# A change to a kernel

A Trainium2 kernel in Tile. Each change is traced through the code before it is run; then its result is given, and at the end why.

## The inputs

From the reference program:

~~~python
D_MODEL = 2048
BATCH = 1
SEQ = 256
DEPTH = 1
MIX_WIDTH = D_MODEL
HEAD_DIM = 128
ATTN_WIDTH = MIX_WIDTH // 2
ATTN_HEADS = ATTN_WIDTH // HEAD_DIM
POOL_WIDTH = MIX_WIDTH - ATTN_WIDTH
POOL_WINDOWS = (2, 4, 8, 16)
POOL_GROUPS = len(POOL_WINDOWS)
POOL_GROUP_WIDTH = POOL_WIDTH // POOL_GROUPS
IN_WIDTH = 3 * ATTN_WIDTH + POOL_WIDTH
MOBA_BLOCK = 256
MOBA_TOPK = 3
Q_CHUNK = 64
REL_BUCKETS = 32
REL_MAX_DIST = 1024
D_FF = 256 * ((8 * D_MODEL // 3 + 255) // 256)
CONV_WIDTH = 3
EPS = 1e-6
NEG = -1e30
kernel_name = 'hybrid_moba_pool_convffn'
_drawn_inputs = setup_inputs
def setup_inputs(seed: int = 0) -> dict:
    key = jax.random.key(seed)
    ks = jax.random.split(key, 16)
    f32 = jnp.float32
    nrm = lambda k, shape, s: jax.random.normal(k, shape, f32) * s
    return {
        'x': nrm(ks[0], (BATCH, SEQ, D_MODEL), 1.0),
        'attn_norm_g': 1.0 + nrm(ks[1], (DEPTH, D_MODEL), 0.02),
        'w_in': nrm(ks[2], (DEPTH, D_MODEL, IN_WIDTH), D_MODEL ** -0.5),
        'q_norm_g': 1.0 + nrm(ks[3], (DEPTH, HEAD_DIM), 0.02),
        'k_norm_g': 1.0 + nrm(ks[4], (DEPTH, HEAD_DIM), 0.02),
        'rel_bias': nrm(ks[5], (ATTN_HEADS, REL_BUCKETS), 0.5),
        'pool_w': nrm(ks[6], (DEPTH, POOL_GROUPS, POOL_GROUP_WIDTH, POOL_GROUP_WIDTH), POOL_GROUP_WIDTH ** -0.5),
        'pool_scale': 1.0 + nrm(ks[7], (DEPTH, POOL_WIDTH), 0.1),
        'w_out': nrm(ks[8], (DEPTH, MIX_WIDTH, D_MODEL), MIX_WIDTH ** -0.5),
        'ffn_norm_g': 1.0 + nrm(ks[9], (DEPTH, D_MODEL), 0.02),
        'w_up': nrm(ks[10], (DEPTH, D_MODEL, 2 * D_FF), D_MODEL ** -0.5),
        'conv_w': nrm(ks[11], (DEPTH, CONV_WIDTH, 2 * D_FF), CONV_WIDTH ** -0.5),
        'conv_b': nrm(ks[12], (DEPTH, 2 * D_FF), 0.01),
        'w_down': nrm(ks[13], (DEPTH, D_FF, D_MODEL), D_FF ** -0.5),
    }
def setup_inputs(seed=0):
    import zlib
    import numpy as np
    out = dict(_drawn_inputs(seed))
    spreads = {}
    factors = {'attn_norm_g': 4.403, 'q_norm_g': 8.0, 'k_norm_g': 8.0, 'ffn_norm_g': 4.177, 'conv_b': 8.0}
    for name, (base, spread) in spreads.items():
        noise = np.random.default_rng([zlib.crc32(name.encode()), seed]).standard_normal(out[name].shape)
        drawn = base * np.exp(spread * noise) if base else spread * noise
        out[name] = __import__('jax').numpy.asarray(drawn.astype(out[name].dtype))
    for name, factor in factors.items():
        out[name] = (out[name] * factor).astype(out[name].dtype)
    return out
~~~

## The kernel

This version passes the check below. Parts that the changes do not touch are left out, as marked.

~~~python
from contextlib import ExitStack
import numpy as np
import concourse.bass as bass
import concourse.tile as tile
from concourse import mybir
from concourse._compat import with_exitstack
F32 = mybir.dt.float32
F32R = mybir.dt.float32r
AF = mybir.ActivationFunctionType
OP = mybir.AluOpType
AX = mybir.AxisListType
P = 128
D = 2048
S = 256
NT = S // P
HD = 128
NH = 8
KT = D // P
DFF = 5632
NF = DFF // P
WINDOWS = (2, 4, 8, 16)
EPS = 1e-6
NEG = -1e30
L = 384
CH = 2048
HALF = CH // 2
AHEAD = 5
FROM = 36
AFTER_DOWN = (97, 145)
RAWS = 4
C_FFN, C_PS, C_QG, C_KG, C_CW, C_CB = 0, 16, 24, 25, 26, 26 + 3 * 2 * NF
NPAR = C_CB + 2 * NF
OK = (0, 4, 12, 8)
WOFF = ((32, 32), (16, 36))
THIRDS = ((0, 8), (8, 16), (16, 22))
SEVEN = 2 * (((1, 2, 3, 4, 5, 6), (1, 2, 3, 4, 5, 6, 7)),) + (((0, 1, 2, 3, 4), (0, 1, 2, 3)),)
EARLY = (37, 38, 40, 42, 44)
PLACES = ((2, 2.5, 3, 3.5, 4, 4.5, 5, 6, 6.5), (0, 0.5, 1, 1.5, 2, 2.5, 3, 4, 4.5, 5, 6, 6.5), (0, 0.5, 1, 1.5, 2, 2.5, 3, 3.5, 4))
def out_order(blocks, pools):
    a, b, *rest = blocks
    return [a[0], a[1], pools[0], b[0], pools[1], b[1], *a[2:], *b[2:]] + [h for c in rest for h in c]
def down_order(size, sevens, nb):
    return [*sevens, *(j for j in range(size) if j not in sevens)] if nb else list(range(size))
def plan():
    rows = [(k, i) for i, k in enumerate(24 * ["tok"] + 25 * ["feat"])]
    makes, t = list(EARLY), 0
    for (g0, g1), sevens, places in zip(THIRDS, SEVEN, PLACES):
        c = rows[-1][1] + 1
        makes += [len(rows) + 4 * int(p) + (5 if p % 1 else 2) for p in places]
        rows += [("feat", c + i) for i in range(4 * (g1 - g0))]
        c = rows[-1][1] + 1
        for nb in range(2):
            for i, j in enumerate(down_order(g1 - g0, sevens[nb], nb)):
                seven = j in sevens[nb]
                if seven:
                    rows.append(("sum", t))
                    t += 1
                rows.append(("rest" if seven else "tok", c + nb * (g1 - g0) + i))
    assert len(makes) == t, (len(makes), t)
    return rows, makes
def bucket(n):
    if n < 16:
        return n
    k = 0
    while n ** 16 >= 16 ** 16 * 64 ** (k + 1):
        k += 1
    return min(16 + k, 31)
@with_exitstack
def layer(ctx: ExitStack, tc: tile.TileContext, xT, wts, mix, par, rel_d, ident_d, icnt_d, out):
    nc = tc.nc
    ctx.enter_context(tc.manual_schedule())
    keep = ctx.enter_context(tc.tile_pool(name="keep", bufs=1))
    wpool = ctx.enter_context(tc.tile_pool(name="wpool", bufs=3))
    mm = ctx.enter_context(tc.tile_pool(name="mm", bufs=2, space=bass.MemoryType.PSUM))
    sm = ctx.enter_context(tc.tile_pool(name="sm", bufs=2, space=bass.MemoryType.PSUM))
    dram = ctx.enter_context(tc.tile_pool(name="dram", bufs=1, space=bass.MemoryType.DRAM))
    ectx = ExitStack()
    early = ectx.enter_context(tc.tile_pool(name="early", bufs=1))
    def acc(name):
        return mm.tile([P, 2, 512], F32, name=name, tag="acc")
    def aux(name):
        return mm.tile([P, 512], F32, name=name, tag="aux", bufs=2)
    def small(name):
        return sm.tile([P, 512], F32, name=name, tag="small")
    pv = keep.tile([P, NPAR], F32, name="pv")
    def col(c):
        return pv[:, c:c + 1]
    raws, wparts = {}, {}
    rows, makes = plan()
    mixed = [dram.tile([P, CH], F32, name=f"mixed{i}", tag=f"mixed{i}") for i in range(len(makes))]
    order = [r for c in range(len(rows)) for r in [c] + [("make", i) for i, m in enumerate(makes) if m == c]][4:]
    def width(c):
        return 1536 if rows[c][0] == "rest" else CH
    late, free, place = {}, [f"raw{i}" for i in range(RAWS)], {}
    def raw_tile(c):
        tag = place[c] = free.pop(0)
        pool = wpool if tag != f"raw{RAWS}" else late["pool"]
        return pool.tile([P, CH], F32, name="raw", tag=tag, bufs=1)
    def load(c, lo=0, n=None, queue=None):
        if c not in raws:
            raws[c] = raw_tile(c)
        if isinstance(c, tuple):
            src, n = mix[c[1]], CH
        else:
            kind, i = rows[c]
            src, n = (mixed if kind == "sum" else wts)[i], n or width(c)
        s = slice(lo, lo + n)
        (queue or nc.sync).dma_start(raws[c][:, s], src[:, s])
    def split_piece(c, lo, n):
        if c not in wparts:
            wparts[c] = high_tile(c), low_tile(c)
        wh, wl = (w[:, lo:lo + n] for w in wparts[c])
        w = raws[c][:, lo:lo + n]
        nc.scalar.activation(wh, w, AF.Copy)
        nc.vector.tensor_tensor(wl, w, wh.bitcast(F32), op=OP.subtract)
    def high_tile(c):
        o = WOFF[rows[c][0] == "feat"][0]
        return wpool.tile([P, CH + 64], F32R, name="wh", tag="wh", bufs=4)[:, o:o + CH]
    def low_tile(c):
        o = WOFF[rows[c][0] == "feat"][1]
        return wpool.tile([P, CH + 64], F32R, name="wl", tag="wl")[:, o:o + CH]
    def split_half(u):
        split_piece(u // 2, (u % 2) * HALF, HALF)
        if u % 2:
            release(u // 2)
    def split(c):
        split_piece(c, 0, CH)
        release(c)
    def high(c):
        wparts[c] = w, = (high_tile(c)[:, :width(c)],)
        nc.scalar.activation(w, raws[c][:, :width(c)], AF.Copy)
    def low(c):
        wh, = wparts[c]
        wl = low_tile(c)[:, :width(c)]
        nc.vector.tensor_tensor(wl, raws[c][:, :width(c)], wh.bitcast(F32), op=OP.subtract)
        wparts[c] = wh, wl
        release(c)
    def make(i):
        r = raws.pop(("make", i))
        t3, t2, t4 = (r[:, k * 512:(k + 1) * 512] for k in (0, 2, 3))
        nc.vector.tensor_tensor(r[:, :1024], r[:, :1024], r[:, 512:1536], op=OP.add)
        nc.vector.tensor_tensor(t2, t3, t2, op=OP.add)
        nc.vector.tensor_tensor(t4, t2, t4, op=OP.add)
        nc.sync.dma_start(mixed[i], r)
        later(2, lambda: refill(("make", i)))
    def half(u):
        c, k = where[u]
        parts = wparts.pop(c) if k else wparts[c]
        return tuple(w[:, k * HALF:(k + 1) * HALF] for w in parts)
    def release(c):
        raws.pop(c)
        refill(c)
    def refill(c):
        free.append(place.pop(c))
        load_next()
    def load_next():
        if order:
            c = order.pop(0)
            if not isinstance(c, tuple) and c < KT // 2:
                load_xT(2 * c, 2 * c + 2)
            load(c)
    def val_half(u, ps):
        ks = (u,) if u < KT - 2 else (KT - 2, KT - 1)
        parts = [half(k) for k in ks] if u < KT - 1 else st.pop("val")
        if u == KT - 2:
            st["val"] = parts
        if u == 0:
            (wh, wl), = parts
            for lo, n in FIRST:
                b, ws = lo // 512, slice(lo, lo + n)
                for a, w in ((0, wh), (1, wh), (0, wl)):
                    for t in range(NT):
                        nc.tensor.matmul(ps[b][:, t, lo % 512:lo % 512 + n], xh[:, 0, a, t * P:(t + 1) * P], w[:, ws],
                                         start=(a == 0 and w is wh and lo % 512 == 0), stop=False,
                                         skip_group_check=True)
            return
        for b in (0, 1) if u < KT - 2 else (u - KT + 2,):
            for k, (wh, wl) in zip(ks, parts):
                for t in range(NT):
                    ws, ts = slice(b * 512, (b + 1) * 512), slice(t * P, (t + 1) * P)
                    for n, (a, w) in enumerate(((0, wh), (0, wl), (1, wh))):
                        nc.tensor.matmul(ps[b][:, t, :], xh[:, k, a, ts], w[:, ws], start=False,
                                         stop=(k == KT - 1 and n == 2), skip_group_check=True)
    def tok_half(u, act, k0, ps, first, last):
        wh, wl = half(u)
        for k in range(2):
            for t in range(NT):
                ws, ts = slice(k * 512, (k + 1) * 512), slice(t * P, (t + 1) * P)
                for n, (a, w) in enumerate(((0, wh), (0, wl), (1, wh))):
                    nc.tensor.matmul(ps[:, t, :], act[:, k0 + k, a, ts], w[:, ws],
                                     start=(first and k == 0 and n == 0),
                                     stop=(last and k == 1 and n == 2))
    def feat_mm(ps, wh, wl, act, ks, first, last):
# ... lines 194 to 203 left out
    def feat_sum(ps, wh, wl, act, ks, first, last):
        for n, (ws, k) in enumerate(ks):
            for i, (w, a) in enumerate(((wh, 0), (wh, 1), (wl, 0))):
                nc.tensor.matmul(ps, w[:, ws], act[:, k, a, :], start=(first and n == 0 and i == 0),
                                 stop=(last and n == len(ks) - 1 and i == 2))
    def feat_half(u, act, k0, ps, first, last, mm=feat_mm):
        wh, wl = half(u)
        for m in range(2):
            mm(ps[m], wh, wl, act,
               [(slice(k * 256 + m * P, k * 256 + (m + 1) * P), k0 + k) for k in range(4)],
               "apart" if first and m == 0 and rows[where[u][0]][1] in AFTER_DOWN else first, last)
    xh = keep.tile([P, KT, 2, S], F32R, name="xh", tag="h")
    xboth = keep.tile([P, KT + 2 * KT * S], F32, name="xboth", tag="c")
    xin = xboth[:, KT:KT + KT * S].rearrange("p (k t) -> p k t", t=S)
    xsq = xboth[:, KT + KT * S:].rearrange("p (a n) -> p a n", a=4)
    ident = keep.tile([P, P], F32, name="ident")
    ones = keep.tile([P, P], F32, name="ones")
    def load_xT(k0, k1, queue=None):
        c = slice(KT + k0 * S if k0 else 0, KT + k1 * S)
        (queue or nc.sync).dma_start(xboth[:, c], xT[:, c])
    def x_split(k0, k1):
        for k in range(k0, k1):
            g = xboth[:, k:k + 1]
            nc.scalar.activation(xh[:, k, 0, :], xin[:, k, :], AF.Copy, scale=g)
            nc.vector.scalar_tensor_tensor(xh[:, k, 1, :], xin[:, k, :], g,
                                           xh[:, k, 0, :].bitcast(F32), op0=OP.mult, op1=OP.subtract)
    nc.vector.memset(ones, 1.0)
    PAD = 16
    rel = early.tile([NH, 32], F32, name="rel")
    rsb = early.tile([NH, L], F32, name="rsb", tag="e", bufs=3)
    icnt = early.tile([P, 4, 16], F32, name="icnt")
    v = early.tile([P, NT, NH * HD], F32, name="v")
    pa = [early.tile([P, 2, PAD + S], F32, name=f"pa{i}") for i in range(3)]
# ... lines 237 to 239 left out
    ps = small("ps_start")
    for _ in range(8):
        nc.tensor.matmul(ps[:, :P], ones, ones, start=True, stop=True)
    def x_first():
        hi, lo = xh[:, 0, 0, :], xh[:, 0, 1, :]
        nc.vector.tensor_scalar(hi, xin[:, 0, :], xboth[:, :1], None, op0=OP.mult)
        nc.vector.scalar_tensor_tensor(lo, xin[:, 0, :], xboth[:, :1], hi.bitcast(F32), op0=OP.mult, op1=OP.subtract)
    FIRST = ((0, 256), (256, 256), (512, 512))
# ... lines 248 to 275 left out
    band = dram.tile([NH, 32, L], F32, name="band")
    def load_consts():
        nc.sync.dma_start(pv, par)
        nc.sync.dma_start(rel, rel_d)
        nc.sync.dma_start(ident, ident_d)
    def load_late():
        nc.sync.dma_start(icnt, icnt_d)
    def bias_rows():
        nc.gpsimd.tensor_copy(rsb[:, S - 16:S], rel[:, 16:])
        ns = [bucket(n) for n in range(S)]
        for b in range(16, ns[-1] + 1):
            n0 = ns.index(b)
            n1 = n0 + ns.count(b)
            nc.gpsimd.tensor_copy(rsb[:, S - n1:S - n0], rel[:, 31 - b:32 - b].to_broadcast([NH, n1 - n0]))
        nc.gpsimd.dma_start(band, rsb[:, None, :].to_broadcast([NH, 32, L]))
    def bias_tile(h0, queue):
        t = early.tile([P, 4, S], F32, name="T", tag="T")
        for q in range(0, P, 32):
            src = bass.AP(tensor=band.tensor, offset=band.offset + h0 * 32 * L + P - 1 - q,
                          ap=[[L - 1, 32], [32 * L, 4], [1, S]])
            queue.dma_start(t[q:q + 32], src)
        return t
    def rsqrt(dst, t, n, pool, tag):
        s, r = tag if isinstance(tag, tuple) else (pool.tile([P, n], F32, name="rs" + i, tag=tag + i)
                                                   for i in ("_s", "_r"))
        nc.scalar.activation(s, t, AF.Ln)
        nc.scalar.activation(r, s, AF.Exp, scale=-0.5)
        nc.vector.tensor_tensor(s, r, r, op=OP.mult)
        nc.vector.scalar_tensor_tensor(s, s, -0.5, t, op0=OP.mult, op1=OP.mult)
        nc.vector.scalar_tensor_tensor(dst, s, 1.5, r, op0=OP.add, op1=OP.mult)
    def mean_sq(dst, ps):
        nc.vector.tensor_scalar(dst, ps, 1.0 / D, EPS, op0=OP.mult, op1=OP.add)
    def row_scale(dst, sq, pool):
        ps = small("ps_row")
        nc.tensor.matmul(ps[:, :S], ones, sq, start=True, stop=True)
        t = pool.tile([P, S], F32, name="trow", tag="trow")
        mean_sq(t, ps[:, :S])
        rsqrt(dst, t, S, pool, "w")
        return t
    st = {}
    qs = keep.tile([P, 1], F32, name="qs")
    e1 = keep.tile([P, NT], F32, name="e1")
    rrow = keep.tile([P, S], F32, name="rrow", tag="rrow")
    def square(a):
        nc.scalar.activation(xsq[:, a, :], xin[:, 4 * a:4 * a + 4, :], AF.Square)
    def add_squares(a, b, n):
        nc.vector.tensor_tensor(xsq[:, a, :n], xsq[:, a, :n], b, op=OP.add)
    def stats1():
        sq = xsq[:, 0, :S]
        t1 = early.tile([P, NT], F32, name="t1")
        trow = row_scale(rrow, sq, early)
        for t in range(NT):
            nc.vector.tensor_tensor_reduce(sq[:, t * P:(t + 1) * P], trow[:, t * P:(t + 1) * P], ident, 1.0, 0.0,
                                           op0=OP.mult, op1=OP.add, accum_out=t1[:, t:t + 1])
        nc.vector.tensor_scalar(e1, t1, EPS, None, op0=OP.mult)
        nc.vector.scalar_tensor_tensor(qs, col(C_QG), HD ** -0.5, col(C_KG), op0=OP.mult, op1=OP.mult)
    def v_evac(ps, b):
        nc.scalar.activation(v[:, :, b * 512:(b + 1) * 512], ps, AF.Copy)
    def raw_heads(ps, name):
        n = early.tile([P, NT * 4, HD], F32, name=name + "n", tag="hn", bufs=3)
        nc.scalar.activation(n, ps.rearrange("p t (h d) -> p (t h) d", d=HD), AF.Copy)
        return n
    def head_norm(n, name):
        sq = early.tile([P, NT * 4, HD], F32, name="sq", tag="sq")
        nc.scalar.activation(sq, n, AF.Square)
        m = early.tile([P, NT * 4], F32, name="m", tag="m")
# ... lines 342 to 345 left out
        r = early.tile([P, NT * 4], F32, name="hr", tag="hr")
# ... lines 347 to 349 left out
    def turn(src, name, n):
        x = early.tile([P, 4, n, 32], F32, name=name + "x", tag="hn" if n == 8 else "ex", bufs=3 if n == 8 else 2)
        nc.vector.transpose(x.rearrange("p j n b -> p n j b"), src.rearrange("p (n j b) -> p n j b", j=4, b=32))
        return x, dram.tile([P, 4 * n * 32], F32, name=name + "d", tag=name + "d")
    def store(xd, queue):
        x, d = xd
        queue.dma_start(d, x.rearrange("p j n b -> p (j n b)"))
    def land(dst, xd, n, queue):
        d = xd[1]
        for j in range(4):
            src = bass.AP(tensor=d.tensor, offset=d.offset + j * n * 32,
                          ap=[[4 * n * 32, 32], [32 * 4 * n * 32, 4], [1, n * 32]])
            queue.dma_start(dst[32 * j:32 * j + 32].rearrange("a i n b -> a i (n b)"), src)
    def head_T(d, name, tag):
        dst = early.tile([P, 4, NT * 4, 32], F32, name=name, tag=tag, bufs=3 if tag == "hn" else 1)
        land(dst, d, NT * 4, nc.gpsimd if tag == "hn" else nc.sync)
        return dst
    def gains(b):
        q = early.tile([P, NT * 4, 4, 32], F32, name="qT", tag="qT")
        nc.scalar.activation(q, st["qT", b].rearrange("p i n b -> p n i b"), AF.Copy, scale=qs)
        st["qT", b] = q.rearrange("p n i b -> p n (i b)")
    hst = {}
    HALVES = ((0, slice(0, P)), (1, slice(P, L)))
    def scores(h, qT, kT, T):
        j = h % 4
        ps = small("ps_s")
# ... lines 376 to 378 left out
        e = early.tile([P, L], F32, name="e", tag="e", bufs=3)
        mx = early.tile([P, 4], F32, name="mx", tag="mx", bufs=3)
# ... lines 381 to 385 left out
        def exps():
            for t, s in HALVES:
                nc.scalar.activation(e[:, s], e[:, s], AF.Exp, bias=mx[:, t:t + 1], accum_out=mx[:, 2 + t:3 + t])
        deferred.append(exps)
    def normalise(h):
        e, mx = hst[h]
        nc.vector.reciprocal(mx[:, 2:4], mx[:, 2:4])
        for t, s in HALVES:
            nc.vector.scalar_tensor_tensor(e[:, s], e[:, s], mx[:, 2 + t:3 + t], rrow[:, :(t + 1) * P],
                                           op0=OP.mult, op1=OP.mult)
    def probs_turn(h):
        hst[h] = turn(hst[h][0], f"e{h}", 3)
    def probs_T(h):
        d = hst[h]
        eT = early.tile([P, 4, 3, 32], F32, name="eT", tag="eT", bufs=3)
        land(eT, d, 3, nc.gpsimd)
        hst[h] = eT
    def head_out(h):
        eT = hst.pop(h)
        ps = aux("ps_av")
# ... lines 406 to 409 left out
        if "cat" not in st:
            st["cat"] = keep.tile([P, KT, 2, S], F32R, name="cat", tag="c")
# ... lines 412 to 414 left out
    def add_halves(dst, ps):
        nc.scalar.activation(dst, ps[:, :, S:], AF.Copy)
        while pending:
            pending.pop(0)()
        nc.vector.tensor_tensor(dst, ps[:, :, :S], dst, op=OP.add)
    def pool_window(ps, g):
        s = early.tile([P, 2, S], F32, name="pst", tag=("sq", "hn")[g % 2], bufs=(1, 3)[g % 2])
        add_halves(s, ps)
        nc.vector.tensor_tensor(pa[0][:, :, PAD:], s, rrow[:, None, :].to_broadcast([P, 2, S]), op=OP.mult)
        st["win", g] = s
    def window_sums(g, d, n):
        for _ in range(n):
            if d == WINDOWS[g]:
                return
            i = d.bit_length()
            cur, nxt = pa[0 if d == 1 else 1 + i % 2], pa[1 + (i + 1) % 2]
            nc.vector.tensor_tensor(nxt[:, :, PAD:], cur[:, :, PAD:], cur[:, :, PAD - d:PAD + S - d], op=OP.add)
            d *= 2
    def window_mean(g):
        s = st["win", g]
        cur = pa[1 + WINDOWS[g].bit_length() % 2]
        w = WINDOWS[g]
        nc.vector.tensor_tensor(cur[:, :, PAD:PAD + w], cur[:, :, PAD:PAD + w],
                                icnt[:, g:g + 1, :w].to_broadcast([P, 2, w]), op=OP.mult)
        nc.vector.scalar_tensor_tensor(s, cur[:, :, PAD:], 1.0 / w, pa[0][:, :, PAD:], op0=OP.mult, op1=OP.subtract)
    def pool_mixed(g):
        s = st.pop(("win", g))
        c = slice(8 + 2 * g, 10 + 2 * g)
        nc.scalar.activation(st["cat"][:, c, 0, :], s, AF.Copy)
        nc.vector.tensor_tensor(st["cat"][:, c, 1, :], s, st["cat"][:, c, 0, :].bitcast(F32), op=OP.subtract)
    def pool_half(u, g0):
        wh, wl = half(u)
        cat = st["cat"]
        for i in range(2):
            g = g0 - i
            ps = [(small if i else aux)("ps_pool")[:, :S] for m in range(2)]
            for m in range(2):
                feat_sum(ps[m], wh, wl, cat,
                         [(slice((2 * i + k) * 256 + m * P, (2 * i + k) * 256 + (m + 1) * P), 8 + 2 * g + k)
                          for k in range(2)], True, True)
            st["pool", i] = ps
        for i in range(2):
            g, ps = g0 - i, st.pop(("pool", i))
            parts = [(8 + 2 * g + m, ps[m], col(C_PS + 2 * g + m)) for m in range(2)]
            for k, src, gc in parts:
                nc.scalar.activation(cat[:, k, 0, :], src, AF.Copy, scale=gc)
            for k, src, gc in parts:
                nc.vector.scalar_tensor_tensor(cat[:, k, 1, :], src, gc, cat[:, k, 0, :].bitcast(F32),
                                               op0=OP.mult, op1=OP.subtract)
    steps, hooks, pre, deferred = [], [], {}, []
    hold, splits, now, agenda, firsts, pending = set(), [], [0], {}, {}, []
    where = []
    def later(n, f):
        agenda.setdefault(now[0] + n, []).append(f)
    def tok_block(post):
        box = {}
        for i in range(8):
            def run(u, i=i):
                if i == 0:
                    box["ps"] = acc("ps_tok")
                tok_half(u, xh, 2 * i, box["ps"], i == 0, i == 7)
                if i == 7:
                    post(box["ps"])
            steps.append([run])
    def feat_block(act, ks, post, final=False):
        box, runs = {}, []
        for i, k0 in enumerate(ks):
            def run(u, i=i, k0=k0):
                if i == 0:
                    box["acc"] = None if final else acc("ps_feat")
                    box["ps"] = [small("ps_feat")[:, :S] if final else box["acc"][:, m, :] for m in range(2)]
                feat_half(u, act(), k0, box["ps"], i == 0, i == len(ks) - 1, feat_sum if final else feat_mm)
                if i == len(ks) - 1:
                    post(box["ps"] if final else box["acc"])
            runs.append([run])
        return runs
    def after(u, f):
        hooks.append((u, f))
    XK = (0, 4, 8, 12)
    box_v = []
    for k in range(KT):
        def run(u):
            if u == 0:
                box_v.extend(acc("ps_val") for _ in range(2))
            val_half(u, box_v)
            if u >= KT - 2:
                nm = "kq"[u - KT + 2]
                st[nm, 0] = raw_heads(box_v[u - KT + 2], nm + "0")
        steps.append([run])
    for nm in "kq":
        tok_block(lambda ps, nm=nm: st.__setitem__((nm, 1), raw_heads(ps, nm + "1")))
    for b in range(2):
        tok_block(lambda ps, b=b: v_evac(ps, b))
    for g in (3, 2, 1, 0):
# ... lines 509 to 514 left out
        else:
            after(e, lambda g=g: (window_sums(g, 1, 1), window_mean(g)))
            after(e + 1, lambda g=g: deferred.append(lambda: pool_mixed(g)))
    for u in range(AHEAD, 8):
        pre[u - AHEAD] = lambda u=u: x_split(u, u + 1)
# ... lines 520 to 530 left out
    after(17, bias_rows)
    after(23, lambda: st.__setitem__(("T", 0), bias_tile(0, nc.gpsimd)))
    for b in range(2):
        for nm, u0, u1 in (("k", (19, 26)[b], (23, 41)[b]), ("q", (22, 36)[b], (26, 39)[b])):
            after(u0, lambda nm=nm, b=b: (st.__setitem__((nm, b), head_norm(st[nm, b], f"{nm}{b}")),
                                          store(st[nm, b], nc.gpsimd)))
            after(u1, lambda nm=nm, b=b: st.__setitem__(
                (nm + "T", b), head_T(st[nm, b], nm + "T", "kT" if nm == "k" else "hn")))
        after((31, 47)[b], lambda b=b: gains(b))
        for j in range(4):
# ... lines 541 to 543 left out
            after(u, lambda h=h, b=b: scores(h, st["qT", b], st["kT", b], st["T", b]))
            after(u + 1, lambda h=h: (normalise(h), probs_turn(h), store(hst[h], nc.gpsimd)))
            after(ul, lambda h=h: probs_T(h))
        if b == 0:
            after(41, lambda: st.__setitem__(("T", 1), bias_tile(4, nc.sync)))
    def open_late():
        ectx.close()
        pool = ctx.enter_context(tc.tile_pool(name="late", bufs=1))
        late["pool"] = pool
        late["prow"] = pool.tile([P, 8], F32, name="prow", tag="prow")
        late["qrow"] = pool.tile([32, 3, 8], F32, name="qrow", tag="qrow")
        late["x2f"] = [block("x2f").rearrange("p (k t) -> p k t", t=S) for _ in range(4)]
        for k0, k1 in ((0, 2), (2, 4), (4, 8), (8, 12), (12, KT)):
            nc.sync.dma_start(x2_tiles(k0, k1), xT[:, KT + k0 * S:KT + k1 * S].rearrange("p (k t) -> p k t", t=S))
        late["sq"] = pool.tile([P, 2, S], F32, name="sq2", tag="y1")
        late["u"] = pool.tile([P, 2, 2 + S], F32, name="u")
        nc.gpsimd.memset(late["u"][:, :, :2], 0.0)
        free.append(f"raw{RAWS}")
        load_next()
    def x2_tiles(k0, k1):
        return late["x2f"][k0 // 4][:, k0 % 4:k0 % 4 + k1 - k0, :]
    def scratch(name):
        return late["pool"].tile([P, 2, S], F32, name=name, tag="fs", bufs=2)
    def block(name, dt=F32):
        return late["pool"].tile([P, 1024], dt, name=name, tag="sums", bufs=6)
    def residual(ps, g):
        x2, s = x2_tiles(2 * g, 2 * g + 2), scratch("fs")
        add_halves(s, ps)
        nc.vector.tensor_tensor(x2, s, x2, op=OP.add)
        if g == 0:
            nc.scalar.activation(late["sq"], x2, AF.Square)
            return
        s = late["pool"].tile([P, 2, S], F32, name="xs", tag="y0")
        nc.scalar.activation(s, x2, AF.Square)
        nc.vector.tensor_tensor(late["sq"], late["sq"], s, op=OP.add)
    def x2_split(g):
        if "h" not in late:
            late["h"] = keep.tile([P, KT, 2, S], F32R, name="x2h", tag="h")
        x2, dst = x2_tiles(2 * g, 2 * g + 2), late["h"]
        for i in range(2):
            nc.scalar.activation(dst[:, 2 * g + i, 0, :], x2[:, i, :], AF.Copy, scale=col(C_FFN + 2 * g + i))
        for i in range(2):
            nc.vector.scalar_tensor_tensor(dst[:, 2 * g + i, 1, :], x2[:, i, :], col(C_FFN + 2 * g + i),
                                           dst[:, 2 * g + i, 0, :].bitcast(F32), op0=OP.mult, op1=OP.subtract)
    def x2_turn(q):
        if q == 0:
            late["x2"] = late["pool"].tile([P, NT, D], F32, name="x2")
        x = block("x2x").rearrange("p (n j b) -> p n j b", n=8, j=4)
        nc.vector.transpose(x.rearrange("p n j b -> p j n b"),
                            x2_tiles(4 * q, 4 * q + 4).rearrange("p j (n b) -> p j n b", b=32))
        d = dram.tile([P, 1024], F32, name="x2d", tag="x2d", bufs=2)
        nc.gpsimd.dma_start(d, x.rearrange("p n j b -> p (n j b)"))
        for i in range(4):
            for t in range(NT):
                dst = late["x2"][32 * i:32 * i + 32, t, q * 512:(q + 1) * 512]
                nc.gpsimd.dma_start(dst.rearrange("c (j f) -> c j f", j=4),
                                    bass.AP(tensor=d.tensor, offset=d.offset + t * 512 + i * 128,
                                            ap=[[1024, 32], [32 * 1024, 4], [1, 128]]))
    def sums2():
        sq, pool = late["sq"], late["pool"]
        x, r, q = sq[:, 1, :], late["prow"], late["qrow"]
        nc.vector.transpose(x, sq[:, 0, :])
# ... lines 606 to 611 left out
        d = dram.tile([32, 8], F32, name="row_d", tag="row_d")
        nc.gpsimd.dma_start(d, q[:, 0, :])
        late["row"] = pool.tile([P, 2, S], F32, name="row", tag="y0")[:, 0, :]
        nc.gpsimd.dma_start(late["row"], bass.AP(tensor=d.tensor, offset=d.offset, ap=[[0, P], [1, S]]))
    def stats2():
        late["rrow"] = keep.tile([P, S], F32, name="rrow2", tag="rrow")
        a, b = scratch("rs0"), scratch("rs1")
        t = a[:, 0, :]
        mean_sq(t.rearrange("p (j a) -> p a j", a=32), late["row"].rearrange("p (a j) -> p a j", j=8))
        rsqrt(late["rrow"], t, S, late["pool"], (a[:, 1, :], b[:, 0, :]))
    o0 = len(steps)
    outs = []
    for g in range(D // 256):
        def post(ps, g=g):
            residual(ps, g)
            if g == D // 256 - 1:
                sq = late["sq"]
                nc.vector.tensor_tensor(sq[:, 0, :], sq[:, 0, :], sq[:, 1, :], op=OP.add)
                sums2()
                x2_split(g)
        outs.append(feat_block(lambda: st["cat"], OK, post))
    pools = [[lambda u, g=g: pool_half(u, g)] for g in (3, 1)]
    steps += out_order(outs, pools)
# ... lines 635 to 637 left out
    def conv_in(ps):
        s = scratch("fs")
        add_halves(s, ps)
        nc.vector.tensor_tensor(late["u"][:, :, 2:], s, late["rrow"][:, None, :].to_broadcast([P, 2, S]), op=OP.mult)
    def conv(f0_, which, apart=None):
        u = late["u"]
        y = late["pool"].tile([P, 2, S], F32, name="y", tag=f"y{which}")
        z = [scratch("z") for _ in range(2)]
        def half_of(m):
            f = f0_ + m
            cw = [col(C_CW + i * 2 * NF + f) for i in range(3)]
            nc.scalar.activation(y[:, m, :], u[:, m, 2:], AF.Identity, scale=cw[2], bias=col(C_CB + f))
            for i in range(2):
                nc.scalar.activation(z[i][:, m, :], u[:, m, 1 - i:1 - i + S], AF.Copy, scale=cw[1 - i])
        half_of(0)
        later(apart, lambda: half_of(1)) if apart else half_of(1)
        return y, z
    def taps(y, z):
        for t in z:
            nc.vector.tensor_tensor(y, y, t, op=OP.add)
        return y
    def gate(ps, g):
        if g == 0:
            stats2()
        conv_in(ps)
        def rest(parts):
            y = late["gate"] = taps(*parts)
            pending.append(lambda: nc.scalar.activation(y, y, AF.Silu))
        def start():
            parts = conv(2 * g, 0)
            later(2, lambda: rest(parts))
        deferred.append(start)
    def value(ps, g, j, seven, end, at_once):
        conv_in(ps)
        def join(y):
            if j == 0:
                late["hid"] = keep.tile([P, KT, 2, S], F32R, name="hid", tag="c")
            hid, ks = late["hid"], slice(2 * j, 2 * j + 2)
            nc.vector.tensor_tensor(y, y, late["gate"], op=OP.mult)
            pending.append(lambda: nc.scalar.activation(hid[:, ks, 0, :], y, AF.Copy))
            if end:
                pending.pop()()
            later(1 if end and at_once else 2, lambda: rest2(y, hid, ks))
        def rest(parts):
            y = taps(*parts)
            if end:
                later(1 if at_once else 2, lambda: join(y))
            else:
                join(y)
        def start():
            if end and at_once:
                later(2, apart)
                return
            parts = conv(NF + 2 * g, 1)
            later(4 if end else 2, lambda: rest(parts))
        def apart():
            parts = conv(NF + 2 * g, 1, 2)
            later(4, lambda: rest(parts))
        deferred.append(start)
        def rest2(y, hid, ks):
            nc.vector.tensor_tensor(hid[:, ks, 1, :], y, hid[:, ks, 0, :].bitcast(F32), op=OP.subtract)
            if seven:
                f = lambda: late.__setitem__(("S", j), left_sums(y, end, at_once))
                later(16, f) if end else f()
    def left_sums(y, alone, at_once):
        s = y.rearrange("p a (b n) -> p (a b) n", n=P)
        parts = block("sums", F32R).rearrange("p (a b n) -> p a b n", a=2, n=P)
        for out_, a, b, op in ((3, 3, 1, OP.subtract), (1, 0, 1, OP.subtract), (0, 3, 0, OP.add), (2, 2, 0, OP.subtract)):
            nc.vector.tensor_tensor(s[:, out_, :], s[:, a, :], s[:, b, :], op=op)
        pending.append(lambda: nc.scalar.activation(parts[:, 0], s, AF.Copy))
        low_part = lambda: nc.vector.tensor_tensor(parts[:, 1], s, parts[:, 0].bitcast(F32), op=OP.subtract)
        if alone:
            pending.pop()()
            later(2, low_part)
        elif at_once:
            later(5, low_part)
        else:
            firsts.setdefault(now[0] + 4, []).append(low_part)
        return parts
    def product(ps, left, right, first, last):
        (ah, al), (wh, wl) = left, right
        for n, (a, w) in enumerate(((ah, wh), (ah, wl), (al, wh))):
            nc.tensor.matmul(ps, a, w, start=(first and n == 0), stop=(last and n == 2), skip_group_check=True)
    def quarters(c):
        return [tuple(w[:, i * 512:(i + 1) * 512] for w in wparts[c]) for i in range(wparts[c][0].shape[1] // 512)]
    def seven_mixed(u, j, run, first):
        c = where[u][0]
        t3, t1, t2, t4 = quarters(c)
        del wparts[c]
        s2, s3, _, s1 = (tuple(late["S", j][:, a, i, :] for a in range(2)) for i in range(4))
        a22 = tuple(late["hid"][:, 2 * j + 1, a, P:] for a in range(2))
        p1, p5, p6, p7 = run["p"]
        product(p6, s2, t2, first, False)
        product(p7, s3, t3, first, False)
        product(run["c"][1][0], a22, t4, (1, 0) in run["left"], False)
        product(p5, s1, t1, first, False)
    def seven_rest(u, j, run, first, last):
        c = where[u][0]
        b11, b22, b21 = quarters(c)
        del wparts[c]
        a11, a12 = (tuple(late["hid"][:, 2 * j + k, a, :P] for a in range(2)) for k in range(2))
        s4 = tuple(late["S", j][:, a, 2, :] for a in range(2))
        c0 = run["c"][0]
        product(run["p"][0], a11, b11, first, last)
        product(c0[0], a12, b21, (0, 0) in run["left"], False)
        product(c0[1], s4, b22, (0, 1) in run["left"], False)
        run["left"] &= {(1, 1)}
        if last:
            a = scratch("sa").rearrange("p a n -> p (a n)")
            nc.scalar.activation(a, run["p"][0], AF.Copy)
            deferred.append(lambda: seven_sums(run, a))
    def seven_sums(run, a):
        x2, c = late["x2"], run["x2"]
        _, p5, p6, p7 = run.pop("p")
        adds = [lambda: nc.vector.tensor_tensor(c(0, 0), a, c(0, 0), op=OP.add),
                lambda: nc.vector.tensor_tensor(c(0, 1), c(0, 1), b, op=OP.subtract),
                lambda: nc.vector.tensor_tensor(c(1, 0), d, c(1, 0), op=OP.add),
                lambda: nc.vector.tensor_tensor(c(1, 1), c(1, 1), d, op=OP.subtract)]
        if run["n"]:
            b = scratch("sb")
        else:
            b = late["pool"].tile([P, 2, S], F32, name="sb", tag="y0")
        b = b.rearrange("p a n -> p (a n)")
        nc.vector.tensor_tensor(b, a, p6, op=OP.subtract)
        if run["n"]:
            adds.pop(0)()
        d = scratch("sd").rearrange("p a n -> p (a n)")
        nc.vector.tensor_tensor(d, b, p7, op=OP.add)
        second = x2[:, :, run["n"] + 512:run["n"] + 1024]
        nc.vector.tensor_tensor(second, second, p5[:, None, :].to_broadcast([P, 2, 512]), op=OP.subtract)
        for i, f in enumerate(adds):
            f() if run["end"] else later((2 if run["n"] else 4) + 2 * min(i, 2), f)
    def eight_products(u, j, run, fresh, last, final):
        hid = late["hid"]
        parts = [half(u), half(u + 1)]
        for t in range(NT):
            for b in range(2):
                cuts, c = [(run["c"][t][b], 0, 512, (t, b) in fresh)], run["c"][t][b]
                if final and t and b:
                    cuts = [(c[:, :256], 0, 256, (t, b) in fresh), (run["spare"][:, :256], 256, 256, True)]
                for ps, lo, m, new in cuts:
                    w = slice(b * 512 + lo, b * 512 + lo + m)
                    for i, (wh, wl) in enumerate(parts):
                        act = tuple(hid[:, 2 * j + i, a, t * P:(t + 1) * P] for a in range(2))
                        product(ps, act, (wh[:, w], wl[:, w]), new and i == 0, last and i == 1)
                    if final and t and not lo:
                        run["done"](t, b * 512, 512)
                    if lo:
                        x2 = late["x2"][:, t, run["n"] + 768:run["n"] + 1024]
                        nc.vector.tensor_tensor(x2, ps, x2, op=OP.add)
                        nc.sync.dma_start(out[:, t, run["n"] + 768:run["n"] + 1024], x2)
            if last and not (final and t):
                run["done"](t, 0, 1024)
            while splits:
                splits.pop()()
    for n, ((g0, g1), sevens) in enumerate(zip(THIRDS, SEVEN)):
        ups = []
        for g in range(g0, g1):
            ups.append(feat_block(lambda: late["h"], XK, lambda ps, g=g: gate(ps, g)))
            ups.append(feat_block(lambda: late["h"], XK,
                                  lambda ps, g=g, j=g - g0, sevens=sevens, end=g == g1 - 1: value(ps, g, j, any(j in s for s in sevens), end, sevens[0][0] == 0 and g >= g1 - 2)))
        u0 = len(steps)
        steps += [h for b in ups for h in b]
        if n == 0:
            for q in range(4):
                after(u0 + 2 + 3 * q, lambda q=q: x2_turn(q))
        for nb in range(2):
            run = {"n": nb * 1024, "end": n == 2 and nb == 1}
            def done(t, lo, m, run=run, n=n, nb=nb):
                x2 = late["x2"][:, t, run["n"] + lo:run["n"] + lo + m]
                c = run["c"][t]
                if m == 1024:
                    parts = [(c[b], x2[:, b * 512:(b + 1) * 512]) for b in range(2)]
                else:
                    parts = [(c[lo // 512], x2)]
                for b, (ps, x) in enumerate(parts):
                    add = lambda ps=ps, x=x: nc.vector.tensor_tensor(x, ps, x, op=OP.add)
                    later(3, add) if not nb and t and b else add()
                if n == 2:
                    k = min(m, 768 - lo) if nb and t else m
                    store = lambda: nc.sync.dma_start(out[:, t, run["n"] + lo:run["n"] + lo + k], x2[:, :k])
                    store() if nb else later(9, store)
            run["done"] = done
            run["x2"] = lambda t, b, run=run: late["x2"][:, t, run["n"] + b * 512:run["n"] + (b + 1) * 512]
            fresh0 = {(t, b) for t in range(NT) for b in range(2)}
            js = down_order(g1 - g0, sevens[nb], nb)
            for j in js:
                def chunk(u, j=j, nb=nb, run=run, sevens=sevens[nb], js=js, fresh0=fresh0, end=n == 2 and nb == 1):
                    if j == js[0]:
                        run["left"] = set(fresh0)
                        pair = [acc("ps_down") for _ in range(2)]
                        ones_ = [[f("ps_down") for f in (aux, small)] for _ in range(2)]
                        twos = [[t[:, b, :] for b in range(2)] for t in pair]
                        if nb:
                            (p6, p7), (p5, p1), (c10, c00), (c01, c11) = twos + ones_
                            run["c"] = [[c00, c01], [c10, c11]]
                        else:
                            run["c"], ((p6, p7), (p5, p1)) = ones_, twos
                        run["p"] = p1, p5, p6, p7
                        run["spare"] = twos[0][0]
                    if j in sevens:
                        seven_mixed(u, j, run, j == sevens[0])
                    else:
                        eight_products(u, j, run, run["left"], j == js[-1], end and j == js[-1])
                        run["left"] = set()
                if j == js[-1]:
                    hold.add(len(steps))
                steps.append([chunk])
                steps.append([lambda u, j=j, run=run, sevens=sevens[nb]: j in sevens and
                              seven_rest(u, j, run, j == sevens[0], j == sevens[-1])])
    for u, f in hooks:
        steps[u].append(f)
    n = len(steps)
    assert n == 2 * wts.shape[0], (n, wts.shape)
    starts = {}
    for c, (kind, i) in enumerate(rows):
        for k in range(1 if kind in ("sum", "rest") else 2):
            where.append((c, k))
        starts[len(where) - k - 1] = c
    assert n == len(where), (n, len(where))
    for u in range(n):
        if u in pre:
            pre[u]()
        if u + AHEAD < 8:
            split_half(u + AHEAD)
        elif u in starts:
            c, now[0] = starts[u] + 2, u
            for f in firsts.pop(u, ()):
# ... lines 866 to 870 left out
            if FROM <= c < len(rows):
                splits.append(lambda c=c: low(c))
                if u not in hold:
                    splits.pop()()
            for i, m in enumerate(makes):
                if m == c:
                    make(i)
# ... lines 878 to 884 left out
def turned(a):
    return a.reshape(-1, 4, 4, 4, 32).transpose(0, 1, 3, 2, 4).reshape(-1, D)
def chunks(w_in, pool_w, w_out, w_up, w_down):
    def tok(w, c0):
        return [w[k:k + 256, c0:c0 + 512].reshape(2, P, 512).transpose(1, 0, 2).reshape(P, HALF)
                for k in range(0, D, 256)]
    mix = []
    def pair(w, k, c0, seven):
        b11, b12, b21, b22 = (w[(k + i) * P:(k + i + 1) * P, c0 + j * 512:c0 + (j + 1) * 512]
                              for i in range(2) for j in range(2))
        if seven:
            mix.append(np.concatenate([b22, b12, b11, b21], axis=1))
            return [np.concatenate([b11, b22], axis=1), np.concatenate([b21, np.zeros_like(b21)], axis=1)]
        return [np.concatenate([b11, b12], axis=1), np.concatenate([b21, b22], axis=1)]
    def feat(w, c0, ks):
        return [w[k * P:(k + 4) * P, c0:c0 + 256].reshape(4, P, 256).transpose(1, 0, 2).reshape(P, HALF) for k in ks]
    XK = (0, 4, 8, 12)
    out = [np.concatenate([w_in[k:k + P, 1024:1536], w_in[k:k + P, :512]], axis=1) for k in range(0, D, P)]
    for c0 in (1536, 512, 2048, 2560):
        out += tok(w_in, c0)
    pw = feat(pool_w[::-1].reshape(4 * 256, 256), 0, (0, 4))
    for g in (3, 2, 1, 0):
        out += feat(w_in, 3072 + 256 * g, XK)
    out += out_order([feat(w_out, 256 * g, OK) for g in range(D // 256)], pw)
    w_down = turned(w_down)
    for (g0, g1), sevens in zip(THIRDS, SEVEN):
        for g in range(g0, g1):
            out += feat(w_up, 256 * g, XK) + feat(w_up, DFF + 256 * g, XK)
        for nb in range(2):
            for j in down_order(g1 - g0, sevens[nb], nb):
                out += pair(w_down, 2 * (g0 + j), 1024 * nb, j in sevens[nb])
    return np.stack([np.concatenate(out[i:i + 2], axis=1) for i in range(0, len(out), 2)]), np.stack(mix)
def kernel(x, attn_norm_g, w_in, q_norm_g, k_norm_g, rel_bias, pool_w, pool_scale,
           w_out, ffn_norm_g, w_up, conv_w, conv_b, w_down):
    import concourse.bacc as bacc
    from concourse.bass_utils import run_bass_kernel_spmd
    x, w_in, pool_w, w_out, w_up, w_down = (np.asarray(a)[0] for a in (x, w_in, pool_w, w_out, w_up, w_down))
    def cols(a):
        a = np.asarray(a)[0]
        return a.reshape(-1, P).T
    par = np.concatenate([cols(ffn_norm_g), cols(pool_scale), cols(q_norm_g),
                          cols(k_norm_g), cols(conv_w), cols(conv_b)], axis=1)
    icnt = np.ones((P, 4, 16), np.float32)
    for g, w in enumerate(WINDOWS):
        icnt[:, g, :w] = np.float32(w) / (np.arange(w) + 1).astype(np.float32)
    wts, mix = chunks(w_in, pool_w, w_out, w_up, w_down)
    arrays = {
        "xT": np.concatenate([cols(attn_norm_g), x.T.reshape(KT, P, S).transpose(1, 0, 2).reshape(P, KT * S)], axis=1),
        "wts": wts,
        "mix": mix,
        "par": par,
        "rel": np.asarray(rel_bias)[:, ::-1],
        "ident": np.eye(P, dtype=np.float32),
        "icnt": icnt,
    }
    arrays = {f"in_{k}": np.ascontiguousarray(a) for k, a in arrays.items()}
    nc = bacc.Bacc("TRN2", target_bir_lowering=False, num_devices=1, dynamic_dma_scratch_size=8192)
    args = [nc.dram_tensor(k, a.shape, mybir.dt.from_np(a.dtype), kind="ExternalInput").ap()
            for k, a in arrays.items()]
    out = nc.dram_tensor("out", (P, NT, D), F32, kind="ExternalOutput").ap()
    with tile.TileContext(nc) as tc:
        layer(tc, *args, out)
    r = run_bass_kernel_spmd(nc, [arrays], core_ids=[0])
    return np.ascontiguousarray(turned(r.results[0]["out"].transpose(1, 0, 2))).reshape(1, S, D)
~~~

## The check

Each version is built for the chip and then run in the instruction-level simulator with its race detector on. The run must end, and the outputs must be finite and agree with the reference within bounds. A version can fail by a data race, a semaphore race, a deadlock, NaN or inf, wrong values, a read of memory that it has not written, or a refusal by the build. The simulator fills memory that was never written with NaN and refuses most reads of bytes that still belong to an earlier tile. Tile gives a tile its slot at its first write; tiles of one tag take their slots in the order in which the code first writes them, while other ready work may be reordered; a deadlock over slots is found when the kernel is built. The race detector takes semaphore waits and drains, with what follows from them, as order. Queue order serves between TensorE's matmuls and transposes, except in the row-tile case below; on another engine it does not order a compute instruction's write after an earlier compute instruction's read, whatever the distance. It also counts as data races, when nothing orders them, two engines on one PSUM bank and 32-partition quadrant, reads included; two matmuls from different row tiles of one tiling mode into one bank and quadrant; and two Pool instructions in which different Q7 cores both read or both write the same 16 partitions, the cores being counted from each operand's start partition. A wait on an engine's compute instruction covers its earlier compute instructions. Most reads of SBUF or PSUM bytes last written under another tensor's name are refused, padding included.

## Change 1, to the kernel above

~~~diff
--- before.py
+++ after.py
@@ -33,14 +33,14 @@
 OK = (0, 4, 12, 8)
 WOFF = ((32, 32), (16, 36))
 THIRDS = ((0, 8), (8, 16), (16, 22))
-SEVEN = 2 * (((1, 2, 3, 4, 5, 6), (1, 2, 3, 4, 5, 6, 7)),) + (((0, 1, 2, 3, 4), (0, 1, 2, 3)),)
-EARLY = (37, 38, 40, 42, 44)
+SEVEN = 2 * (2 * ((1, 2, 3, 4, 5, 6, 7),),) + (((0, 1, 2, 3, 4), (0, 1, 2, 3)),)
+EARLY = (16, 27, 37, 38, 40, 42, 44)
 PLACES = ((2, 2.5, 3, 3.5, 4, 4.5, 5, 6, 6.5), (0, 0.5, 1, 1.5, 2, 2.5, 3, 4, 4.5, 5, 6, 6.5), (0, 0.5, 1, 1.5, 2, 2.5, 3, 3.5, 4))
 def out_order(blocks, pools):
     a, b, *rest = blocks
     return [a[0], a[1], pools[0], b[0], pools[1], b[1], *a[2:], *b[2:]] + [h for c in rest for h in c]
-def down_order(size, sevens, nb):
-    return [*sevens, *(j for j in range(size) if j not in sevens)] if nb else list(range(size))
+def down_order(size, sevens):
+    return [*sevens, *(j for j in range(size) if j not in sevens)]
 def plan():
     rows = [(k, i) for i, k in enumerate(24 * ["tok"] + 25 * ["feat"])]
     makes, t = list(EARLY), 0
@@ -50,7 +50,7 @@
         rows += [("feat", c + i) for i in range(4 * (g1 - g0))]
         c = rows[-1][1] + 1
         for nb in range(2):
-            for i, j in enumerate(down_order(g1 - g0, sevens[nb], nb)):
+            for i, j in enumerate(down_order(g1 - g0, sevens[nb])):
                 seven = j in sevens[nb]
                 if seven:
                     rows.append(("sum", t))
@@ -556,10 +556,12 @@
         for k0, k1 in ((0, 2), (2, 4), (4, 8), (8, 12), (12, KT)):
             nc.sync.dma_start(x2_tiles(k0, k1), xT[:, KT + k0 * S:KT + k1 * S].rearrange("p (k t) -> p k t", t=S))
         late["sq"] = pool.tile([P, 2, S], F32, name="sq2", tag="y1")
-        late["u"] = pool.tile([P, 2, 2 + S], F32, name="u")
-        nc.gpsimd.memset(late["u"][:, :, :2], 0.0)
+        new_u()
         free.append(f"raw{RAWS}")
         load_next()
+    def new_u():
+        late["u"] = late["pool"].tile([P, 2, 2 + S], F32, name="u", tag="u")
+        nc.gpsimd.memset(late["u"][:, :, :2], 0.0)
     def x2_tiles(k0, k1):
         return late["x2f"][k0 // 4][:, k0 % 4:k0 % 4 + k1 - k0, :]
     def scratch(name):
@@ -659,6 +661,8 @@
     def gate(ps, g):
         if g == 0:
             stats2()
+        elif any(g == g0 for g0, _ in THIRDS):
+            new_u()
         conv_in(ps)
         def rest(parts):
             y = late["gate"] = taps(*parts)
@@ -698,14 +702,18 @@
             nc.vector.tensor_tensor(hid[:, ks, 1, :], y, hid[:, ks, 0, :].bitcast(F32), op=OP.subtract)
             if seven:
                 f = lambda: late.__setitem__(("S", j), left_sums(y, end, at_once))
-                later(16, f) if end else f()
+                later(1, f) if end else f()
     def left_sums(y, alone, at_once):
         s = y.rearrange("p a (b n) -> p (a b) n", n=P)
-        parts = block("sums", F32R).rearrange("p (a b n) -> p a b n", a=2, n=P)
+        if alone:
+            pair = [late["pool"].tile([P, n], F32R, name="sums7", tag=tag)[:, :512] for n, tag in ((516, "u"), (512, "y0"))]
+        else:
+            pair = list(block("sums", F32R).rearrange("p (a n) -> p a n", a=2)[:, a, :] for a in range(2))
+        pair = [t.rearrange("p (b n) -> p b n", n=P) for t in pair]
         for out_, a, b, op in ((3, 3, 1, OP.subtract), (1, 0, 1, OP.subtract), (0, 3, 0, OP.add), (2, 2, 0, OP.subtract)):
             nc.vector.tensor_tensor(s[:, out_, :], s[:, a, :], s[:, b, :], op=op)
-        pending.append(lambda: nc.scalar.activation(parts[:, 0], s, AF.Copy))
-        low_part = lambda: nc.vector.tensor_tensor(parts[:, 1], s, parts[:, 0].bitcast(F32), op=OP.subtract)
+        pending.append(lambda: nc.scalar.activation(pair[0], s, AF.Copy))
+        low_part = lambda: nc.vector.tensor_tensor(pair[1], s, pair[0].bitcast(F32), op=OP.subtract)
         if alone:
             pending.pop()()
             later(2, low_part)
@@ -713,7 +721,7 @@
             later(5, low_part)
         else:
             firsts.setdefault(now[0] + 4, []).append(low_part)
-        return parts
+        return pair
     def product(ps, left, right, first, last):
         (ah, al), (wh, wl) = left, right
         for n, (a, w) in enumerate(((ah, wh), (ah, wl), (al, wh))):
@@ -724,7 +732,7 @@
         c = where[u][0]
         t3, t1, t2, t4 = quarters(c)
         del wparts[c]
-        s2, s3, _, s1 = (tuple(late["S", j][:, a, i, :] for a in range(2)) for i in range(4))
+        s2, s3, _, s1 = (tuple(t[:, i, :] for t in late["S", j]) for i in range(4))
         a22 = tuple(late["hid"][:, 2 * j + 1, a, P:] for a in range(2))
         p1, p5, p6, p7 = run["p"]
         product(p6, s2, t2, first, False)
@@ -736,7 +744,7 @@
         b11, b22, b21 = quarters(c)
         del wparts[c]
         a11, a12 = (tuple(late["hid"][:, 2 * j + k, a, :P] for a in range(2)) for k in range(2))
-        s4 = tuple(late["S", j][:, a, 2, :] for a in range(2))
+        s4 = tuple(t[:, 2, :] for t in late["S", j])
         c0 = run["c"][0]
         product(run["p"][0], a11, b11, first, last)
         product(c0[0], a12, b21, (0, 0) in run["left"], False)
@@ -795,7 +803,7 @@
         for g in range(g0, g1):
             ups.append(feat_block(lambda: late["h"], XK, lambda ps, g=g: gate(ps, g)))
             ups.append(feat_block(lambda: late["h"], XK,
-                                  lambda ps, g=g, j=g - g0, sevens=sevens, end=g == g1 - 1: value(ps, g, j, any(j in s for s in sevens), end, sevens[0][0] == 0 and g >= g1 - 2)))
+                                  lambda ps, g=g, j=g - g0, sevens=sevens, end=g == g1 - 1: value(ps, g, j, any(j in s for s in sevens), end, g >= g1 - 2)))
         u0 = len(steps)
         steps += [h for b in ups for h in b]
         if n == 0:
@@ -820,7 +828,7 @@
             run["done"] = done
             run["x2"] = lambda t, b, run=run: late["x2"][:, t, run["n"] + b * 512:run["n"] + (b + 1) * 512]
             fresh0 = {(t, b) for t in range(NT) for b in range(2)}
-            js = down_order(g1 - g0, sevens[nb], nb)
+            js = down_order(g1 - g0, sevens[nb])
             for j in js:
                 def chunk(u, j=j, nb=nb, run=run, sevens=sevens[nb], js=js, fresh0=fresh0, end=n == 2 and nb == 1):
                     if j == js[0]:
@@ -911,7 +919,7 @@
         for g in range(g0, g1):
             out += feat(w_up, 256 * g, XK) + feat(w_up, DFF + 256 * g, XK)
         for nb in range(2):
-            for j in down_order(g1 - g0, sevens[nb], nb):
+            for j in down_order(g1 - g0, sevens[nb]):
                 out += pair(w_down, 2 * (g0 + j), 1024 * nb, j in sevens[nb])
     return np.stack([np.concatenate(out[i:i + 2], axis=1) for i in range(0, len(out), 2)]), np.stack(mix)
 def kernel(x, attn_norm_g, w_in, q_norm_g, k_norm_g, rel_bias, pool_w, pool_scale,
~~~

### Trace

1. The diff, hunk by hunk.
- `SEVEN`: both column halves of thirds 0 and 1 now use (1..7). `EARLY` gains 16 and 27. `down_order` loses `nb` and always puts the sevens first.
- `plan()`: calls the new `down_order`.
- `open_late`: `u` is made by `new_u()`, now under tag "u", and the two pad columns are memset on Pool.
- `gate`: calls `new_u()` at g = 8 and g = 16.
- `rest2`: the end chunk runs `left_sums` after `later(1)` instead of `later(16)`.
- `left_sums`: when `alone`, the high part goes to tag "u" and the low part to tag "y0", both F32R. Otherwise a "sums" block is cut in two. It returns a pair.
- `seven_mixed` and `seven_rest`: index the pair.
- `value` call: `at_once` becomes `g >= g1 - 2` for every third.
- `js` and `chunks`: call the new `down_order`.

2. Do the counts in `plan()` agree? The sums number 14 + 14 + 9 = 37. The makes number 7 + 9 + 12 + 9 = 37, so `assert len(makes) == t` holds. A seven takes a "sum" row and a "rest" row of one step each, and a plain j takes one "tok" row of two steps. Step counts per third are therefore unchanged, and `n == 2 * wts.shape[0]` still holds. `mix` is appended in the same `down_order` that assigns `t`.

3. Is each `mixed[i]` written before its sum row is loaded? Third 0 needs indices 0..13, and 7 + 9 = 16 are made by then. Third 1 needs 14..27, and 28 are made. Index 27 is consumed last in the second column half, far after its make. Third 2 starts at index 28, its own first make. This closes.

4. Is the raw tile for make 0 loaded when `make(0)` runs at c = 16? `order` holds ..., 16, ("make", 0), 17, ... Four rows are loaded at the start and each release loads one more. After rows 0..16 are released, 21 items are loaded: rows 0..16, make 0, and rows 17, 18, 19. The pop finds its key. `later(2, ...)` lands on u = 30, also a start, and row 17 is already loaded. The raw of c = 27 goes the same way with one extra item. Fine.

5. Are the accumulation starts right now that nb = 0 begins with a seven? For nb = 0, `run["c"]` is the aux/small pairs, and the p banks are the two acc tiles. `seven_mixed` starts c[1][0] and the p banks except p1. `seven_rest` starts p1, c[0][0] and c[0][1], then `run["left"] &= {(1, 1)}`. The closing `eight_products` for j = 0 gets fresh = {(1,1)} and starts c[1][1]. Third 2 already follows this pattern. The flags are sound, and each bank holds one group.

6. Do the new operands fit? The "u" tile is 2·258 = 516 columns and "sums7" asks for [P, 516], sliced to 512, so the size matches. "y0" is 512 columns. All writers are ScalarE and VectorE in SBUF, and the F32R outputs feed matmuls as the block did. No growth in space.

7. Is S7 present at its first use? With E the last value step, `apart` falls near E+2, `rest` 4 later, `join` 1, `rest2` 1, `left_sums` 1, so about E+9 or E+10. Sevens 1..6 take 12 steps, so j = 7 comes at about E+13. The key exists. `parts` for j = 1..6 use six "sums" blocks, which matches `bufs=6`.

8. Who else uses tag "u" while S7's high part lives? The conv reads of the old `u` for value j = 7 are traced before `left_sums`. The next writer is `new_u()` in `gate` at g = 8 or 16, traced after nb = 1 of the third. The later `conv_in` writes only `u[:, :, 2:]`, and `new_u` memsets the pad again. The Pool memset waits on the matmuls that read S7, all of which are earlier work. Closed by `elif any(g == g0 for g0, _ in THIRDS)`.

9. Who else uses tag "y0" while S7's low part lives? `late["gate"]` is read last in `join` (`y * late["gate"]`), before `left_sums`, so that end is fine. S7 is now read in both halves: `seven_mixed` and `seven_rest` with j = 7 in nb = 0, and again in nb = 1, because both tuples end in 7. The low part must stay until the last seven of nb = 1. Between these stands `seven_sums`, which no hunk touches:
`b = late["pool"].tile([P, 2, S], F32, name="sb", tag="y0")` when `run["n"]` is 0.
It is queued by `seven_rest` at the last seven of nb = 0 and needs a slot at
`nc.vector.tensor_tensor(b, a, p6, op=OP.subtract)`.
The pool "late" has `bufs=1`, so "y0" has a single slot, still held by "sums7".

10. Does that wait resolve? The write of `b` needs the release of "sums7", which depends on all its readers, including the matmuls of j = 7 in nb = 1. Those sit on TensorE behind the first chunk of nb = 1, which takes `pair = [acc("ps_down") for _ in range(2)]`. Tag "acc" has two buffers, both holding p6, p7, p5 and p1 of nb = 0. Their release needs `seven_sums` to read p6 (the very write of `b`), then p7 for `d` and p5 for `second`. So VectorE's `b` waits for TensorE's j = 7 of nb = 1, and TensorE's first product of nb = 1 waits for VectorE's `b`. MATMULs keep program order, and the order here is manual, so j = 7 cannot overtake.

11. Did the earlier kernel avoid this? There S7 was a "sums" block used only in nb = 1, so "y0" was free at `sb`. In the new third 2 the end chunk j = 5 is not a seven, so `sb` is safe there. The trouble arises in third 0, at its first `seven_sums`.

12. Remaining places: `at_once` for j = 6 in thirds 0 and 1 moves its low part to `later(5)`, about E+1, before its use near E+11. The end chunk's `y` in "y1" is free once `low_part` has run, and the next value `y` comes a third later. Lines that drain `agenda` and `deferred` are left out, but no placement of them puts `sb` after nb = 1's reads without leaving the acc tiles held.

13. Weighing: everything but tag "y0" closes. The cycle of steps 9 and 10 follows on every schedule, since both slot counts are fixed and `sb` is traced between two reads of "sums7". The forecast is a deadlock over slots, found at build.

Verdict before the run: it deadlocks (chance of passing: 4 in 100).

### Result

The version deadlocked.

~~~text
DeadlockException: Deadlock detected!
Tile sums_3697 (needed by I-3787, InstActivation from kernel.py::715) is waiting for a slot of tag 'sums' (without tag= or offset=, a tile's tag is its name) of pool 'late' (bufs=6); all of that tag's slots are held by sums_3073, sums_3074, sums_3281, sums_3282, sums_3489, sums_3490.
Tile raw_3796 (needed by I-3797, InstDMACopy from kernel.py::108) is waiting for a slot of tag 'raw4' of pool 'late' (bufs=1); all of that tag's slots are held by raw_3598.
If the tiles on a line above must be live at the same time, raise bufs= for their tag or give some of them another tag.
  line 953, in kernel: with tile.TileContext(nc) as tc:
~~~

## Trying a fix

The message names tag "sums", bufs=6: sums_3697 waits for the copy at line 715, and its six holders come in three pairs. In `left_sums`, `pair = list(block("sums", F32R)... for a in range(2))` evaluates `block` once per `a`, so each chunk takes two blocks. Chunks 1, 2 and 3 fill six slots, all needed by later products; chunk 4 finds none. Trace steps 6 and 7 counted one block each. The line on raw_3796, waiting for raw_3598 in "raw4", is likely a consequence. One block must be made first and then cut. Behind this stands the slot cycle of steps 9 and 10 on "y0", also real. There `sb` must leave "y0"; scratch serves if `a` is added before `d` is written, as the second column half already does.

~~~diff
--- before.py
+++ after.py
@@ -709,5 +709,6 @@
             pair = [late["pool"].tile([P, n], F32R, name="sums7", tag=tag)[:, :512] for n, tag in ((516, "u"), (512, "y0"))]
         else:
-            pair = list(block("sums", F32R).rearrange("p (a n) -> p a n", a=2)[:, a, :] for a in range(2))
+            both = block("sums", F32R).rearrange("p (a n) -> p a n", a=2)
+            pair = [both[:, a, :] for a in range(2)]
         pair = [t.rearrange("p (b n) -> p b n", n=P) for t in pair]
         for out_, a, b, op in ((3, 3, 1, OP.subtract), (1, 0, 1, OP.subtract), (0, 3, 0, OP.add), (2, 2, 0, OP.subtract)):
@@ -762,12 +763,7 @@
                 lambda: nc.vector.tensor_tensor(c(1, 0), d, c(1, 0), op=OP.add),
                 lambda: nc.vector.tensor_tensor(c(1, 1), c(1, 1), d, op=OP.subtract)]
-        if run["n"]:
-            b = scratch("sb")
-        else:
-            b = late["pool"].tile([P, 2, S], F32, name="sb", tag="y0")
-        b = b.rearrange("p a n -> p (a n)")
+        b = scratch("sb").rearrange("p a n -> p (a n)")
         nc.vector.tensor_tensor(b, a, p6, op=OP.subtract)
-        if run["n"]:
-            adds.pop(0)()
+        adds.pop(0)()
         d = scratch("sd").rearrange("p a n -> p (a n)")
         nc.vector.tensor_tensor(d, b, p7, op=OP.add)
~~~

Six chunks now take six "sums" blocks, and S7 keeps "u" and "y0" through both halves. `sb` and `sa` fill the two "fs" slots; the add of `a` precedes `d`, which takes the slot of `a`. The deferred adds release `b` and `d` before the next half's scratch tiles need them. No space is added. The remaining risk is the left-out agenda: the low part of S7 must be traced before its first product, by a margin of about one step. Chance of passing: 82 in 100.

The patched version passed the check.

The run confirms the two cures together; neither hunk ran alone, so the "y0" cycle is not proven by a run, and the patched version was not run on a chip. The patch cures the fault. For the first column half it gives up the deferred add of `a`. Two corrections: "steps 6 and 7 counted one block each" should name steps 1 and 7, and "`sb` must leave" is too strong: moving the low part to another tag would break that cycle too, though this was not tried. The releases and the one-step margin rest on left-out lines.

## Why change 1 failed

The element expression of a generator is evaluated once for each item, so an allocating call written there takes one tile per item. That is Python's rule; Tile's is that a tile takes its slot at its first write, from a tag with `bufs` slots. The earlier kernel was protected by `parts = block("sums", F32R)`, one call before the slicing. For "y0" the rule is that no tile may ask for a single slot before a read of its holder that in turn waits for the new tile.

On a chip. The build stops while the instructions are being ordered, so no program exists and nothing reaches a chip.

The trace in hindsight. The outcome was reached by a cause other than the one reported: step 10 decided it with tag "y0", while the message names 'sums'. Step 7 is false: "use six "sums" blocks, which matches `bufs=6`"; the generator asks for 12 for j = 1..6. Step 1 is false: "a "sums" block is cut in two"; two blocks are made, half of each used. Step 13's "everything but tag "y0" closes" is false for the same reason.

The cycle of steps 9 and 10 agrees with the printed code. The patched version moves `sb` to `scratch`, so it lacks that fault. Step 12 leans on left-out lines that drain `agenda` and `deferred`. The deadlock did not settle the doubts about "u", `EARLY` or the starts; the patched version, which keeps those edits and passes, does for the simulator.

To carry over. When a change moves a tile allocation into a comprehension or generator, count how often the allocating call is evaluated and compare the live tiles with `bufs`.
